# A change to a kernel

A Trainium2 kernel in Tile. Each change is traced through the code before it is run; then its result is given, and at the end why.

## The inputs

From the reference program:

~~~python
D_MODEL = 2048
BATCH = 1
SEQ = 512
DEPTH = 1
N_MIXERS = 4
D_FF = 4 * D_MODEL
NORM_EPS = 1e-6
FNET_GROUPS = 8
FNET_GC = D_MODEL // FNET_GROUPS
CONV_WIDTH = 31
GRID_W = 64
NA_HEADS = 16
NA_HEAD_DIM = D_MODEL // NA_HEADS
NA_WIN_H = 8
NA_WIN_W = 16
NA_QCOLS = 16
NA_KBAND = 2 * NA_WIN_W
S5_GC = 16
S5_GROUPS = D_MODEL // S5_GC
S5_STATE = 64
kernel_name = "hybrid_fnet_conformer_natten_s5_encoder"
~~~

The reference program's inputs, by name, type and shape:

~~~text
x: float32 [1, 512, 2048]
mix_norm: float32 [1, 2048]
fnet_w: float32 [1, 2048, 2048]
fnet_b: float32 [1, 2048]
conv_w_in: float32 [0, 2048, 4096]
conv_b_in: float32 [0, 4096]
conv_w_dw: float32 [0, 31, 2048]
conv_b_dw: float32 [0, 2048]
conv_ln_g: float32 [0, 2048]
conv_ln_b: float32 [0, 2048]
conv_w_out: float32 [0, 2048, 2048]
conv_b_out: float32 [0, 2048]
na_w_qkv: float32 [0, 2048, 6144]
na_q_gain: float32 [0, 128]
na_k_gain: float32 [0, 128]
na_rpb: float32 [0, 16, 15, 31]
na_w_o: float32 [0, 2048, 2048]
s5_w_in: float32 [0, 2048, 2048]
s5_a_re: float32 [0, 2, 128, 64]
s5_a_im: float32 [0, 2, 128, 64]
s5_log_dt: float32 [0, 2, 128]
s5_b_re: float32 [0, 2, 128, 64, 16]
s5_b_im: float32 [0, 2, 128, 64, 16]
s5_c_re: float32 [0, 2, 128, 16, 64]
s5_c_im: float32 [0, 2, 128, 16, 64]
s5_d: float32 [0, 128, 16]
s5_w_glu: float32 [0, 2048, 4096]
mlp_norm: float32 [1, 2048]
mlp_w1: float32 [1, 2048, 8192]
mlp_w2: float32 [1, 8192, 2048]
~~~

## The kernel

This version passes the check below.

~~~python
from contextlib import ExitStack
import numpy as np
import concourse.bass as bass
import concourse.tile as tile
from concourse import mybir
from concourse._compat import with_exitstack
F32 = mybir.dt.float32
F32R = mybir.dt.float32r
AF = mybir.ActivationFunctionType
ALU = mybir.AluOpType
P = 128
S = 512
D = 2048
DFF = 8192
G = 8
GC = D // G
EPS = 1e-6
NP = 258
NQ = 256
NT = P + 2 + P
NF = D // P
NE = 8
ZR = 40
POOL_ADDS = (0, 1, 2, 4, 6, 8, 10, 12)
AHEAD = 3
ORDERED = (mybir.EngineType.PE, mybir.EngineType.Activation, mybir.EngineType.DVE, mybir.EngineType.Pool)
ORTHO = 1.0 / float(np.sqrt(S * GC))
_A = np.arange(128)
_B = np.r_[128, 255:128:-1]
_GROUPS = np.arange(G)[:, None] * GC
_COLS = (_GROUPS[:, :, None] + np.stack([_A, _B])[None]).ravel()
_HALF = np.arange(128)
_FIRST = np.r_[_HALF, 128, 256 - _HALF[1:]]
_ORDER = np.r_[_FIRST, S - _FIRST[1:], 256]
_C1 = [("cc", P + 1), ("ss", P - 1)]
_C2 = [("tab", 4 * NT), ("zq", 1), ("sx", 1)]
_C3 = [("ex", G * P), ("ones", P)]
def _offsets(parts):
    off, at = {}, 0
    for name, n in parts:
        off[name] = at
        at += n
    return off, at
def _constants():
    c = np.arange(P)
    odd = (c % 2).astype(np.float64)
    cc = np.cos(2 * np.pi * ((c[:, None] * c[None, :]) % GC) / GC)
    cc[0] = 1 - odd
    cc[:, 0] = 1 - odd
    ss = np.sin(2 * np.pi * ((c[:, None] * c[None, :]) % GC) / GC)
    c1 = [cc, odd[:, None], ss[:, 1:]]
    kp = np.r_[_HALF, 128, 0]
    kq = np.r_[128, _HALF[1:]]
    tabs = []
    for t in range(4):
        n = _ORDER.reshape(2, P, 2)[t // 2, :, t % 2, None]
        tabs += [np.cos(2 * np.pi * ((n * kp) % S) / S) * ORTHO, np.sin(2 * np.pi * ((n * kq) % S) / S) * ORTHO]
    zq = np.ones((P, 1))
    zq[0] = 0.0
    sx = np.where((np.arange(P)[:, None] % 16) < G, 1.0, -1.0)
    c2 = [*tabs, zq, sx]
    ex = np.zeros((P, G, P))
    for g in range(G):
        ex[g, g] = odd
        ex[32 + g, g] = odd
    c3 = [ex.reshape(P, G * P), np.ones((P, P))]
    return [np.concatenate(v, 1).astype(np.float32) for v in (c1, c2, c3)]
@with_exitstack
def fnet_mlp_kernel(ctx: ExitStack, tc, xt, xz, g1t, g2t, bt, wl, wx, w1, w2, c1, c2, c3, out):
    nc = tc.nc
    small = ctx.enter_context(tc.tile_pool(name="small", bufs=1))
    wraw = ctx.enter_context(tc.tile_pool(name="wraw", bufs=3))
    wspl = ctx.enter_context(tc.tile_pool(name="wspl", bufs=2))
    tmp = ctx.enter_context(tc.tile_pool(name="tmp", bufs=2))
    ps = ctx.enter_context(tc.tile_pool(name="ps", bufs=8, space=bass.MemoryType.PSUM))
    keep = ctx.enter_context(tc.tile_pool(name="keep", bufs=1))
    def f32(t):
        return t.bitcast(F32)
    def bank():
        return ps.tile([P, 512], F32, name="ps")
    def load_w(src):
        raw = wraw.tile([P, D], F32, name="raw", tag="raw")
        nc.sync.dma_start(out=raw, in_=src)
        return raw
    def w_tiles():
        hi = wspl.tile([P, D], F32R, name="w_hi", tag="w_hi")
        lo = wspl.tile([P, D], F32R, name="w_lo", tag="w_lo")
        return hi, lo
    def split_w(raw, hi=None, lo=None):
        if hi is None:
            hi, lo = w_tiles()
        nc.scalar.copy(out=hi, in_=raw)
        nc.vector.tensor_tensor(out=lo, in0=raw, in1=f32(hi), op=ALU.subtract)
        return hi, lo
    def mm3(out_ps, l_hi, l_lo, r_hi, r_lo, start, stop):
        nc.tensor.matmul(out_ps, l_hi, r_hi, start=start, stop=False)
        nc.tensor.matmul(out_ps, l_hi, r_lo, start=False, stop=False)
        nc.tensor.matmul(out_ps, l_lo, r_hi, start=False, stop=stop)
    def rsqrt(pool, v, shape, tag):
        sq = pool.tile(shape, F32, name=f"sq_{tag}")
        nc.scalar.activation(out=sq, in_=v, func=AF.Sqrt)
        y = pool.tile(shape, F32, name=f"y_{tag}")
        nc.vector.reciprocal(out=y, in_=sq)
        t = pool.tile(shape, F32, name=f"t_{tag}")
        nc.vector.tensor_tensor(out=t, in0=y, in1=y, op=ALU.mult)
        nc.vector.tensor_tensor(out=t, in0=t, in1=v, op=ALU.mult)
        nc.vector.tensor_scalar(out=t, in0=t, scalar1=-0.5, scalar2=1.5, op0=ALU.mult, op1=ALU.add)
        r = pool.tile(shape, F32, name=f"r_{tag}")
        nc.vector.tensor_tensor(out=r, in0=y, in1=t, op=ALU.mult)
        return r
    def in_program_order(first):
        info = mybir.DependencyInfo(mybir.DependencyClass.NoSync, mybir.DependencyReason.DATA)
        ahead = {}
        for ins in nc.cur_bb.bb.instructions[first:]:
            if ins.engine in ORDERED:
                if ins.engine in ahead:
                    tc.add_manual_dep(ins, ahead[ins.engine], info, reason="program order")
                ahead[ins.engine] = ins.name
    start = len(nc.cur_bb.bb.instructions)
    warm = small.tile([P, 1], F32, name="warm")
    nc.vector.memset(warm, 1.0)
    nc.scalar.activation(out=warm, in_=warm, func=AF.Sqrt)
    g1_sb = small.tile([P, NF], F32, name="g1_sb")
    g2_sb = small.tile([P, NF], F32, name="g2_sb")
    b_sb = small.tile([P, NF], F32, name="b_sb")
    ones = small.tile([P, 2], F32, name="ones")
    ones_r = small.tile([P, P], F32R, name="ones_r")
    pq = tc.alloc_tile_pool(name="pq", bufs=1, side="right")
    p_hi = [pq.tile([P, NP], F32R, name=f"p_hi{g}") for g in range(G)]
    p_lo = [pq.tile([P, NP], F32R, name=f"p_lo{g}") for g in range(G)]
    q_hi = [pq.tile([P, NQ], F32R, name=f"q_hi{g}") for g in range(G)]
    q_lo = [pq.tile([P, NQ], F32R, name=f"q_lo{g}") for g in range(G)]
    xs = pq.tile([P, NP], F32R, name="xs")
    wxs = pq.tile([P, D], F32R, name="wxs")
    ph = tc.alloc_tile_pool(name="ph", bufs=1, side="right")
    ph2 = tc.alloc_tile_pool(name="ph2", bufs=2, side="right")
    o1, n1 = _offsets(_C1)
    o2, n2 = _offsets(_C2)
    o3, n3 = _offsets(_C3)
    c1_sb = ph.tile([P, n1], F32, name="c1_sb")
    c2_sb = ph.tile([P, n2], F32, name="c2_sb")
    ex_r = ph.tile([P, G * P], F32R, name="ex_r")
    x1 = [keep.tile([P, S], F32, name=f"x1_{f}") for f in range(NF)]
    xz_sb = ph.tile([P, 2 * S + 2], F32, name="xz_sb")
    z8 = ph.tile([P, S], F32R, name="z8")
    wx_raw = wraw.tile([P, D], F32, name="wx_raw", tag="raw")
    nc.scalar.dma_start(out=c1_sb, in_=c1)
    nc.scalar.dma_start(out=g1_sb, in_=g1t)
    nc.scalar.dma_start(out=xz_sb[0:ZR], in_=xz)
    for f in range(NF):
        nc.sync.dma_start(out=x1[f], in_=xt[f * P:(f + 1) * P, :])
    nc.vector.memset(f32(ex_r), 0.0)
    nc.vector.memset(f32(z8), 0.0)
    nc.vector.memset(ones, 1.0)
    nc.vector.memset(wx_raw, 0.0)
    nc.gpsimd.dma_start(out=ex_r[0:ZR], in_=c3[0:ZR, o3["ex"]:o3["ex"] + G * P])
    for t in [*p_hi, *p_lo, xs]:
        nc.gpsimd.memset(f32(t)[:, 257:NP], 0.0)
    nc.sync.dma_start(out=c2_sb, in_=c2)
    for o in (0, 32, 64):
        nc.sync.dma_start(out=wx_raw[o:o + 2 * G, :], in_=wx)
    ccx = c1_sb[:, o1["cc"]:o1["cc"] + P + 1]
    ssx = c1_sb[:, o1["ss"]:o1["ss"] + P - 1]
    tab = c2_sb[:, o2["tab"]:o2["tab"] + 4 * NT]
    zq = c2_sb[:, o2["zq"]:o2["zq"] + 1]
    sx = c2_sb[:, o2["sx"]:o2["sx"] + 1]
    def chunk(v, t):
        return v.rearrange("p (h k q) -> p h q k", h=2, q=2)[:, t // 2, t % 2]
    H = D // 2
    raw = ph.tile([P, G, 4, 256], F32, name="raw")
    acc = tmp.tile([P, 2, S], F32, name="acc", tag="tmp")
    squared = {}
    def square(f):
        sq = ph2.tile([P, S], F32, name="sq", tag="s", bufs=4)
        nc.scalar.activation(out=sq, in_=x1[f], func=AF.Square)
        squared[f] = sq
        part = int(f not in POOL_ADDS)
        eng = nc.vector if part else nc.gpsimd
        mine = [i for i in range(NF) if (i not in POOL_ADDS) == part]
        if f == mine[1]:
            eng.tensor_tensor(out=acc[:, part], in0=squared[mine[0]], in1=sq, op=ALU.add)
        elif f > mine[1]:
            eng.tensor_tensor(out=acc[:, part], in0=acc[:, part], in1=sq, op=ALU.add)
    def fold_channels(g):
        xa, xb = x1[2 * g], x1[2 * g + 1]
        s = ph2.tile([P, S], F32, name="s", tag="s", bufs=4)
        ee = ph2.tile([P, S], F32, name="ee")
        oo = ph2.tile([P, S], F32, name="oo")
        ga = g1_sb[:, 2 * g:2 * g + 1]
        nc.scalar.mul(out=s, in_=xb, mul=g1_sb[:, 2 * g + 1:2 * g + 2])
        nc.vector.scalar_tensor_tensor(out=oo, in0=xa, scalar=ga, in1=s, op0=ALU.mult, op1=ALU.subtract)
        nc.vector.scalar_tensor_tensor(out=ee, in0=xa, scalar=ga, in1=s, op0=ALU.mult, op1=ALU.add)
        return ee, oo
    def selfpaired():
        z0, z1 = xz_sb[0:ZR, 0:S], xz_sb[0:ZR, S:2 * S]
        zh = ph2.tile([P, S], F32R, name="zh", tag="s", bufs=4)
        nc.scalar.mul(out=z1, in_=z1, mul=xz_sb[0:ZR, 2 * S + 1:2 * S + 2])
        nc.vector.scalar_tensor_tensor(
            out=z0, in0=z0, scalar=xz_sb[0:ZR, 2 * S:2 * S + 1], in1=z1, op0=ALU.mult, op1=ALU.subtract
        )
        nc.scalar.copy(out=zh[32:ZR], in_=z0[32:ZR])
        nc.vector.tensor_tensor(out=z8[32:ZR], in0=z0[32:ZR], in1=f32(zh)[32:ZR], op=ALU.subtract)
        nc.scalar.copy(out=z8[0:G], in_=z0[0:G])
    def channel_dft(g, ee, oo):
        banks = [bank(), bank()]
        for t in range(4):
            o = (t % 2) * 256 + P + 1
            nc.tensor.matmul(banks[t // 2][:, o:o + P - 1], chunk(oo, t), ssx, start=True, stop=True)
        for t in range(4):
            o = (t % 2) * 256
            pb = banks[t // 2]
            nc.tensor.matmul(pb[:, o:o + P + 1], chunk(ee, t), ccx, start=True, stop=False)
            nc.tensor.matmul(pb[:, o:o + P], chunk(z8, t), ex_r[:, g * P:(g + 1) * P], start=False, stop=True)
        return banks
    def keep_raw(g, banks):
        for h, copy in enumerate((nc.vector.tensor_copy, nc.scalar.copy)):
            copy(out=raw[:, g, 2 * h:2 * h + 2], in_=banks[h].rearrange("p (t k) -> p t k", t=2))
    def square_sums():
        vp = bank()[:, :8]
        for t in range(4):
            for part in range(2):
                nc.tensor.matmul(
                    vp[:, 2 * t:2 * t + 2], chunk(acc[:, part], t), ones, start=part == 0, stop=part == 1
                )
        return vp
    def scale_tables(vp, f):
        mv = ph.tile([P, 4], F32, name="mv")
        nc.vector.tensor_scalar(
            out=mv, in0=vp.rearrange("p (t k) -> p t k", k=2)[:, :, 0], scalar1=1.0 / D, scalar2=EPS,
            op0=ALU.mult, op1=ALU.add,
        )
        folded[f] = fold(f)
        r1 = rsqrt(ph, mv, [P, 4], "r1")
        for t in range(4):
            ts = tab[:, t * NT:(t + 1) * NT]
            nc.vector.tensor_scalar(out=ts, in0=ts, scalar1=r1[:, t:t + 1], scalar2=None, op0=ALU.mult)
    def parity_products(lhs, lo, width):
        bk = bank()
        outs = bk[:, 0:width], bk[:, width:2 * width]
        for odd in (1, 0):
            for t in (odd, 3 - odd):
                nc.tensor.matmul(outs[odd], lhs(t), tab[:, t * NT + lo:t * NT + lo + width], start=t < 2, stop=t >= 2)
        return outs
    def cos_columns(even, odd):
        full = ph2.tile([P, NP], F32, name="full", tag="ee")
        nc.vector.tensor_tensor(out=full[:, 0:P], in0=even[:, 0:P], in1=odd[:, 0:P], op=ALU.add)
        nc.vector.tensor_tensor(out=full[:, P + 1:256], in0=even[:, 1:P], in1=odd[:, 1:P], op=ALU.subtract)
        nc.vector.tensor_tensor(
            out=full[:, P:257:P], in0=even[:, P:P + 2], in1=odd[:, P:P + 2], op=ALU.subtract
        )
        return full[:, :257]
    def sin_columns(even, odd):
        full = ph2.tile([P, NP], F32, name="full", tag="oo")
        nc.vector.tensor_tensor(out=full[:, 0:P], in0=odd, in1=even, op=ALU.add)
        nc.vector.tensor_tensor(out=full[:, P:256], in0=odd, in1=even, op=ALU.subtract)
        return full[:, :256]
    def odd_columns(odd_ps):
        odd = ph2.tile([P, P + 2], F32, name="odd", tag="s", bufs=4)[:, :odd_ps.shape[1]]
        nc.scalar.copy(out=odd, in_=odd_ps)
        return odd
    def position_dft(g):
        cp = parity_products(lambda t: raw[:, g, t, 0:P], 0, P + 2)
        sp = parity_products(lambda t: raw[:, g, t, P:], P + 2, P)
        return cp, sp
    def position_columns(cp, sp):
        c_odd, s_odd = odd_columns(cp[1]), odd_columns(sp[1])
        return cos_columns(cp[0], c_odd), sin_columns(sp[0], s_odd)
    def position_split(g, fp, fq):
        nc.scalar.copy(out=p_hi[g][:, :257], in_=fp)
        nc.scalar.mul(out=q_hi[g], in_=fq, mul=zq)
        nc.vector.tensor_tensor(out=p_lo[g][:, :257], in0=fp, in1=f32(p_hi[g])[:, :257], op=ALU.subtract)
        nc.vector.scalar_tensor_tensor(out=q_lo[g], in0=fq, scalar=zq, in1=f32(q_hi[g]), op0=ALU.mult, op1=ALU.subtract)
    def split_wx():
        nc.scalar.copy(out=wxs, in_=wx_raw)
        nc.gpsimd.tensor_tensor(out=wxs[64:128], in0=wx_raw[64:128], in1=f32(wxs)[64:128], op=ALU.subtract)
    def fold(f):
        if f >= NF:
            raw_w = load_w(w1[f - NF])
            return raw_w[:, :H], raw_w[:, H:]
        raw_w = load_w(wl[f])
        fw = tmp.tile([P, H], F32, name="fold", tag="tmp")
        nc.vector.tensor_tensor(out=fw, in0=raw_w[:, :H], in1=raw_w[:, H:], op=ALU.add)
        nc.vector.tensor_tensor(out=raw_w[:, :H], in0=raw_w[:, :H], in1=raw_w[:, H:], op=ALU.subtract)
        return fw, raw_w[:, :H]
    def split_high(f, src):
        hi, lo = w_tiles()
        w = src[0].shape[1]
        for i, part in enumerate(src):
            nc.scalar.copy(out=hi[:, i * w:(i + 1) * w], in_=part)
        return hi, lo
    def split_low(src, hi, lo, i):
        w = src[0].shape[1]
        cs = slice(i * w, (i + 1) * w)
        nc.vector.tensor_tensor(out=lo[:, cs], in0=src[i], in1=f32(hi[:, cs]), op=ALU.subtract)
    channels = {}
    pending = {}
    def emit_dft(g):
        pending[g] = channel_dft(g, *channels.pop(g))
    for g in range(G):
        square(2 * g)
        channels[g] = fold_channels(g)
        square(2 * g + 1)
        if g == 0:
            selfpaired()
        if g >= AHEAD:
            keep_raw(g - AHEAD, pending.pop(g - AHEAD))
        if g == G - 1:
            vp = square_sums()
        emit_dft(g)
    nc.gpsimd.dma_start(out=ones_r, in_=c3[:, o3["ones"]:o3["ones"] + P])
    folded = {}
    scale_tables(vp, 0)
    for g in sorted(pending):
        keep_raw(g, pending.pop(g))
    w_split = {}
    banks_f = (bank(), bank())
    def linear_p(f, gs, mp):
        hi, lo = w_split[f]
        for g in gs:
            cs = slice(g * P, (g + 1) * P)
            mm3(mp[:, :NP], hi[:, cs], lo[:, cs], p_hi[g], p_lo[g], g == 0, False)
    def linear_x(f, mp):
        nc.tensor.matmul(mp[:, :NP], wxs[:, f * P:(f + 1) * P], xs, start=False, stop=True)
    def linear_q(f, gs, mq):
        hi, lo = w_split[f]
        for g in gs:
            cs = slice(H + g * P, H + (g + 1) * P)
            mm3(mq[:, :NQ], hi[:, cs], lo[:, cs], q_hi[g], q_lo[g], g == 0, g == G - 1)
    mp, mq = banks_f
    xcol = ph.tile([P, 4, 16, G], F32, name="xcol")
    src = raw[:, :, :, P].rearrange("p g t -> p t g").unsqueeze(2)
    nc.vector.tensor_copy(out=xcol, in_=src.broadcast_to([P, 4, 16, G]))
    even, odd = parity_products(lambda t: xcol[:, t].rearrange("p a b -> p (a b)"), 0, P + 2)
    pend = {g: position_dft(g) for g in range(2)}
    cols = {}
    for g in range(G + 1):
        if g < G:
            cols[g] = position_columns(*pend.pop(g))
        if g == 0:
            w_split[0] = split_high(0, folded[0])
            for i in range(2):
                split_low(folded[0], *w_split[0], i)
        if g == 0:
            full = cos_columns(even, odd_columns(odd))
            nc.scalar.mul(out=xs[:, :257], in_=full, mul=sx)
            nc.vector.scalar_tensor_tensor(
                out=xs[32:64, :257], in0=full[32:64], scalar=sx[32:64], in1=f32(xs)[32:64, :257], op0=ALU.mult, op1=ALU.subtract
            )
        if g == 2:
            folded[1] = fold(1)
        if g == 4:
            w_split[1] = split_high(1, folded[1])
        if g == 5:
            for i in range(2):
                split_low(folded[1], *w_split[1], i)
        if g == 6:
            split_wx()
        if g:
            position_split(g - 1, *cols.pop(g - 1))
        if g + 2 < G:
            pend[g + 2] = position_dft(g + 2)
        if g:
            linear_p(0, [g - 1], mp)
            linear_q(0, [g - 1], mq)
    linear_x(0, mp)
    nc.sync.dma_start(out=g2_sb, in_=g2t)
    nc.sync.dma_start(out=b_sb, in_=bt)
    ph2.release()
    ph.release()
    hp_pool = ctx.enter_context(tc.tile_pool(name="hs", bufs=1))
    h_hi = [hp_pool.tile([P, S], F32R, name=f"h_hi{f}") for f in range(NF)]
    h_lo = [hp_pool.tile([P, S], F32R, name=f"h_lo{f}") for f in range(NF)]
    sqacc = hp_pool.tile([P, S], F32, name="sqacc")
    def evacuate(f, mp, mq):
        bf = b_sb[:, f:f + 1]
        xx = x1[f]
        both = bass.AP(tensor=mp.tensor, offset=mp.offset, ap=[mp.ap[0], (1, 2), (1, 256)])
        xv = xx.rearrange("p (t k) -> p t k", t=2)
        yield nc.vector.scalar_tensor_tensor(out=xv, in0=both, scalar=bf, in1=xv, op0=ALU.add, op1=ALU.add)
        yield nc.vector.tensor_tensor(out=xx[:, 1:256], in0=xx[:, 1:256], in1=mq[:, 1:256], op=ALU.subtract)
        yield nc.vector.tensor_tensor(out=xx[:, 256:511], in0=xx[:, 256:511], in1=mq[:, 1:256], op=ALU.add)
        yield nc.scalar.mul(out=h_hi[f], in_=xx, mul=g2_sb[:, f:f + 1])
    folded[2] = fold(2)
    for f in range(NF):
        if f:
            mp, mq = bank(), bank()
            linear_p(f, range(G), mp)
            linear_x(f, mp)
            linear_q(f, range(G), mq)
        n = f + 2
        w_split[n] = split_high(n, folded[n])
        ev = evacuate(f, mp, mq)
        next(ev)
        split_low(folded[n], *w_split[n], 0)
        next(ev)
        split_low(folded[n], *w_split[n], 1)
        for _ in ev:
            pass
        if f + 3 < NF + 2:
            folded[f + 3] = fold(f + 3)
    pq.release()
    for f in range(NF):
        nc.vector.scalar_tensor_tensor(
            out=h_lo[f], in0=x1[f], scalar=g2_sb[:, f:f + 1], in1=f32(h_hi[f]), op0=ALU.mult, op1=ALU.subtract
        )
    waiting = [bank(), bank()]
    for j in range(2):
        hi, lo = w_split[NF + j]
        for f in range(NF):
            cs = slice(f * P, (f + 1) * P)
            nc.tensor.matmul(waiting[j], hi[:, cs], h_hi[f], start=f == 0, stop=False)
            nc.tensor.matmul(waiting[j], lo[:, cs], h_hi[f], start=False, stop=False)
    for j in range(2):
        hi = w_split[NF + j][0]
        for f in range(NF):
            nc.tensor.matmul(waiting[j], hi[:, f * P:(f + 1) * P], h_lo[f], start=False, stop=f == NF - 1)
    in_program_order(start)
    ml = ctx.enter_context(tc.tile_pool(name="ml", bufs=1, side="right"))
    def mlp_norm_scale():
        sq = tmp.tile([P, 2, S], F32R, name="sq", tag="tmp")
        sq_hi, sq_lo = sq[:, 0], sq[:, 1]
        nc.scalar.copy(out=sq_hi, in_=sqacc)
        nc.vector.tensor_tensor(out=sq_lo, in0=sqacc, in1=f32(sq_hi), op=ALU.subtract)
        rp = bank()
        nc.tensor.matmul(rp, ones_r, sq_hi, start=True, stop=False)
        nc.tensor.matmul(rp, ones_r, sq_lo, start=False, stop=True)
        v = sqacc
        nc.vector.tensor_scalar(out=v, in0=rp, scalar1=1.0 / D, scalar2=EPS, op0=ALU.mult, op1=ALU.add)
        return rsqrt(ml, v, [P, S], "r2")
    for f in range(NF):
        if f == 0:
            nc.scalar.activation(out=sqacc, in_=x1[f], func=AF.Square)
        else:
            sqf = tmp.tile([P, 2, S], F32, name="sqf", tag="tmp")[:, 0]
            nc.scalar.activation(out=sqf, in_=x1[f], func=AF.Square)
            nc.vector.tensor_tensor(out=sqacc, in0=sqacc, in1=sqf, op=ALU.add)
    def mlp1_matmuls(j):
        hi, lo = split_w(load_w(w1[j]))
        hp = bank()
        for f in range(NF):
            cs = slice(f * P, (f + 1) * P)
            mm3(hp, hi[:, cs], lo[:, cs], h_hi[f], h_lo[f], f == 0, f == NF - 1)
        return hp
    a_hi = [None] * 8
    a_lo = [None] * 8
    def mlp1_activation(jj, hp, r2):
        ra = tmp.tile([P, 2, S], F32, name="ra", tag="tmp")
        rel, act = ra[:, 0], ra[:, 1]
        nc.vector.scalar_tensor_tensor(out=rel, in0=hp, scalar=0.0, in1=r2, op0=ALU.max, op1=ALU.mult)
        nc.vector.tensor_tensor(out=act, in0=rel, in1=rel, op=ALU.mult)
        a_hi[jj] = ml.tile([P, S], F32R, name=f"a_hi{jj}")
        a_lo[jj] = ml.tile([P, S], F32R, name=f"a_lo{jj}")
        nc.scalar.copy(out=a_hi[jj], in_=act)
        nc.vector.tensor_tensor(out=a_lo[jj], in0=act, in1=f32(a_hi[jj]), op=ALU.subtract)
    r2 = None
    for e in range(NE):
        for jj in range(8):
            if e or jj >= len(waiting):
                hp = mlp1_matmuls(e * 8 + jj)
                if r2 is None:
                    waiting.append(hp)
                    r2 = mlp_norm_scale()
                    for i, hp in enumerate(waiting):
                        mlp1_activation(i, hp, r2)
                else:
                    mlp1_activation(jj, hp, r2)
        for dp in range(8):
            hi, lo = split_w(load_w(w2[e * 8 + dp]))
            yp = [bank(), bank()]
            last = e == NE - 1 and dp == 7
            order = [(k, u) for u in range(2) for k in range(8)] if last else [(k, u) for k in range(8) for u in range(2)]
            for k, u in order:
                cs = slice(k * 256 + u * P, k * 256 + (u + 1) * P)
                mm3(yp[u], hi[:, cs], lo[:, cs], a_hi[k], a_lo[k], k == 0, k == 7)
            for u in range(2):
                d = dp * 2 + u
                nc.vector.tensor_tensor(out=x1[d], in0=x1[d], in1=yp[u], op=ALU.add)
                if e == NE - 1:
                    nc.sync.dma_start(out=out[d * P:(d + 1) * P, :], in_=x1[d])
def kernel(**inputs):
    import concourse.bacc as bacc
    from concourse.bass_utils import run_bass_kernel_spmd
    x = np.asarray(inputs["x"])[0]
    wf = np.asarray(inputs["fnet_w"])[0][:, _COLS]
    w1 = np.asarray(inputs["mlp_w1"])[0][_COLS]
    w2 = np.asarray(inputs["mlp_w2"])[0][:, _COLS]
    g1 = np.asarray(inputs["mix_norm"])[0]
    xt = x.T[:, _ORDER]
    wf4 = wf.reshape(G, GC, NF, P)
    c1, c2, c3 = _constants()
    xz = np.zeros((ZR, 2 * S + 2), x.dtype)
    for o in (0, 32):
        xz[o:o + G] = np.concatenate([xt[0::GC], xt[128::GC], g1[0::GC, None], g1[128::GC, None]], 1)
    arrays = {
        "xt": xt[_COLS],
        "xz": xz,
        "g1t": g1[_COLS].reshape(NF, P).T,
        "g2t": np.asarray(inputs["mlp_norm"])[0][_COLS].reshape(NF, P).T,
        "bt": np.asarray(inputs["fnet_b"])[0][_COLS].reshape(NF, P).T,
        "wl": np.stack([wf4[:, _A], wf4[:, _B]]).transpose(3, 2, 0, 1, 4).reshape(NF, P, D),
        "wx": np.concatenate([wf[0::GC], wf[128::GC]]),
        "w1": w1.reshape(NF, P, DFF // P, P).transpose(2, 1, 0, 3).reshape(DFF // P, P, D),
        "w2": w2.reshape(NE, 8, P, 8, 256).transpose(0, 3, 2, 1, 4).reshape(NE * 8, P, D),
        "c1": c1,
        "c2": c2,
        "c3": c3,
    }
    arrays = {f"in_{k}": np.ascontiguousarray(v) for k, v in arrays.items()}
    nc = bacc.Bacc("TRN2", target_bir_lowering=False, num_devices=1)
    args = [
        nc.dram_tensor(k, v.shape, mybir.dt.from_np(v.dtype), kind="ExternalInput").ap()
        for k, v in arrays.items()
    ]
    args.append(nc.dram_tensor("out_0", (D, S), F32, kind="ExternalOutput").ap())
    with tile.TileContext(nc) as tc:
        fnet_mlp_kernel(tc, *args)
    res = run_bass_kernel_spmd(nc, [arrays], core_ids=[0]).results[0]["out_0"]
    full = np.empty((S, D), np.float32)
    full[np.ix_(_ORDER, _COLS)] = res.T
    return full[None]
~~~

## The check

Each version is built for the chip and then run in the instruction-level simulator with its race detector on. The run must end, and the outputs must be finite and agree with the reference within bounds. A version can fail by a data race, a semaphore race, a deadlock, NaN or inf, wrong values, a read of memory that it has not written, or a refusal by the build. The simulator fills memory that was never written with NaN and refuses most reads of bytes that still belong to an earlier tile. Tile gives a tile its slot at its first write; tiles of one tag take their slots in the order in which the code first writes them, while other ready work may be reordered; a deadlock over slots is found when the kernel is built. The race detector takes semaphore waits and drains, with what follows from them, as order. Queue order serves between TensorE's matmuls and transposes, except in the row-tile case below; on another engine it does not order a compute instruction's write after an earlier compute instruction's read, whatever the distance. It also counts as data races, when nothing orders them, two engines on one PSUM bank and 32-partition quadrant, reads included; two matmuls from different row tiles of one tiling mode into one bank and quadrant; and two Pool instructions in which different Q7 cores both read or both write the same 16 partitions, the cores being counted from each operand's start partition. A wait on an engine's compute instruction covers its earlier compute instructions. Most reads of SBUF or PSUM bytes last written under another tensor's name are refused, padding included.

## Change 1, to the kernel above

~~~diff
--- before.py
+++ after.py
@@ -22,7 +22,11 @@
 NE = 8
 ZR = 40
 POOL_ADDS = (0, 1, 2, 4, 6, 8, 10, 12)
-AHEAD = 3
+AHEAD = 2
+WARM = 22
+EARLY = (6,)
+PACE = 2
+RAW_V = (1, 3)
 ORDERED = (mybir.EngineType.PE, mybir.EngineType.Activation, mybir.EngineType.DVE, mybir.EngineType.Pool)
 ORTHO = 1.0 / float(np.sqrt(S * GC))
 _A = np.arange(128)
@@ -120,6 +124,11 @@
     warm = small.tile([P, 1], F32, name="warm")
     nc.vector.memset(warm, 1.0)
     nc.scalar.activation(out=warm, in_=warm, func=AF.Sqrt)
+    idle = small.tile([P, P], F32, name="idle")
+    nc.vector.memset(idle, 0.0)
+    idle_ps = bank()
+    for _ in range(WARM):
+        nc.tensor.matmul(idle_ps[:, :P], idle, idle, start=True, stop=True)
     g1_sb = small.tile([P, NF], F32, name="g1_sb")
     g2_sb = small.tile([P, NF], F32, name="g2_sb")
     b_sb = small.tile([P, NF], F32, name="b_sb")
@@ -144,9 +153,9 @@
     xz_sb = ph.tile([P, 2 * S + 2], F32, name="xz_sb")
     z8 = ph.tile([P, S], F32R, name="z8")
     wx_raw = wraw.tile([P, D], F32, name="wx_raw", tag="raw")
-    nc.scalar.dma_start(out=c1_sb, in_=c1)
     nc.scalar.dma_start(out=g1_sb, in_=g1t)
     nc.scalar.dma_start(out=xz_sb[0:ZR], in_=xz)
+    nc.scalar.dma_start(out=c1_sb, in_=c1)
     for f in range(NF):
         nc.sync.dma_start(out=x1[f], in_=xt[f * P:(f + 1) * P, :])
     nc.vector.memset(f32(ex_r), 0.0)
@@ -171,19 +180,19 @@
     acc = tmp.tile([P, 2, S], F32, name="acc", tag="tmp")
     squared = {}
     def square(f):
-        sq = ph2.tile([P, S], F32, name="sq", tag="s", bufs=4)
-        nc.scalar.activation(out=sq, in_=x1[f], func=AF.Square)
-        squared[f] = sq
+        squared[f] = ph2.tile([P, S], F32, name="sq", tag="sq", bufs=3)
+        nc.scalar.activation(out=squared[f], in_=x1[f], func=AF.Square)
+    def add_square(f):
         part = int(f not in POOL_ADDS)
         eng = nc.vector if part else nc.gpsimd
         mine = [i for i in range(NF) if (i not in POOL_ADDS) == part]
         if f == mine[1]:
-            eng.tensor_tensor(out=acc[:, part], in0=squared[mine[0]], in1=sq, op=ALU.add)
+            eng.tensor_tensor(out=acc[:, part], in0=squared[mine[0]], in1=squared[f], op=ALU.add)
         elif f > mine[1]:
-            eng.tensor_tensor(out=acc[:, part], in0=acc[:, part], in1=sq, op=ALU.add)
+            eng.tensor_tensor(out=acc[:, part], in0=acc[:, part], in1=squared[f], op=ALU.add)
     def fold_channels(g):
         xa, xb = x1[2 * g], x1[2 * g + 1]
-        s = ph2.tile([P, S], F32, name="s", tag="s", bufs=4)
+        s = ph2.tile([P, S], F32, name="s", tag="s")
         ee = ph2.tile([P, S], F32, name="ee")
         oo = ph2.tile([P, S], F32, name="oo")
         ga = g1_sb[:, 2 * g:2 * g + 1]
@@ -193,14 +202,12 @@
         return ee, oo
     def selfpaired():
         z0, z1 = xz_sb[0:ZR, 0:S], xz_sb[0:ZR, S:2 * S]
-        zh = ph2.tile([P, S], F32R, name="zh", tag="s", bufs=4)
         nc.scalar.mul(out=z1, in_=z1, mul=xz_sb[0:ZR, 2 * S + 1:2 * S + 2])
         nc.vector.scalar_tensor_tensor(
             out=z0, in0=z0, scalar=xz_sb[0:ZR, 2 * S:2 * S + 1], in1=z1, op0=ALU.mult, op1=ALU.subtract
         )
-        nc.scalar.copy(out=zh[32:ZR], in_=z0[32:ZR])
-        nc.vector.tensor_tensor(out=z8[32:ZR], in0=z0[32:ZR], in1=f32(zh)[32:ZR], op=ALU.subtract)
-        nc.scalar.copy(out=z8[0:G], in_=z0[0:G])
+        nc.scalar.copy(out=z8[0:ZR], in_=z0)
+        nc.vector.tensor_tensor(out=z8[32:ZR], in0=z0[32:ZR], in1=f32(z8)[32:ZR], op=ALU.subtract)
     def channel_dft(g, ee, oo):
         banks = [bank(), bank()]
         for t in range(4):
@@ -213,7 +220,8 @@
             nc.tensor.matmul(pb[:, o:o + P], chunk(z8, t), ex_r[:, g * P:(g + 1) * P], start=False, stop=True)
         return banks
     def keep_raw(g, banks):
-        for h, copy in enumerate((nc.vector.tensor_copy, nc.scalar.copy)):
+        for h in range(2):
+            copy = nc.vector.tensor_copy if h == 0 and g in RAW_V else nc.scalar.copy
             copy(out=raw[:, g, 2 * h:2 * h + 2], in_=banks[h].rearrange("p (t k) -> p t k", t=2))
     def square_sums():
         vp = bank()[:, :8]
@@ -231,9 +239,12 @@
         )
         folded[f] = fold(f)
         r1 = rsqrt(ph, mv, [P, 4], "r1")
-        for t in range(4):
+        for t in (1, 0, 2, 3):
             ts = tab[:, t * NT:(t + 1) * NT]
-            nc.vector.tensor_scalar(out=ts, in0=ts, scalar1=r1[:, t:t + 1], scalar2=None, op0=ALU.mult)
+            if t % 3:
+                nc.vector.tensor_scalar(out=ts, in0=ts, scalar1=r1[:, t:t + 1], scalar2=None, op0=ALU.mult)
+            else:
+                nc.scalar.mul(out=ts, in_=ts, mul=r1[:, t:t + 1])
     def parity_products(lhs, lo, width):
         bk = bank()
         outs = bk[:, 0:width], bk[:, width:2 * width]
@@ -255,7 +266,7 @@
         nc.vector.tensor_tensor(out=full[:, P:256], in0=odd, in1=even, op=ALU.subtract)
         return full[:, :256]
     def odd_columns(odd_ps):
-        odd = ph2.tile([P, P + 2], F32, name="odd", tag="s", bufs=4)[:, :odd_ps.shape[1]]
+        odd = ph2.tile([P, P + 2], F32, name="odd", tag="sq", bufs=3)[:, :odd_ps.shape[1]]
         nc.scalar.copy(out=odd, in_=odd_ps)
         return odd
     def position_dft(g):
@@ -275,7 +286,7 @@
         nc.gpsimd.tensor_tensor(out=wxs[64:128], in0=wx_raw[64:128], in1=f32(wxs)[64:128], op=ALU.subtract)
     def fold(f):
         if f >= NF:
-            raw_w = load_w(w1[f - NF])
+            raw_w = load_w(w1[f - NF + len(EARLY)])
             return raw_w[:, :H], raw_w[:, H:]
         raw_w = load_w(wl[f])
         fw = tmp.tile([P, H], F32, name="fold", tag="tmp")
@@ -297,16 +308,22 @@
     def emit_dft(g):
         pending[g] = channel_dft(g, *channels.pop(g))
     for g in range(G):
-        square(2 * g)
+        if g == 0:
+            square(0)
         channels[g] = fold_channels(g)
-        square(2 * g + 1)
         if g == 0:
             selfpaired()
+        else:
+            add_square(2 * g - 2)
+            add_square(2 * g - 1)
+            square(2 * g)
+        square(2 * g + 1)
         if g >= AHEAD:
             keep_raw(g - AHEAD, pending.pop(g - AHEAD))
-        if g == G - 1:
-            vp = square_sums()
         emit_dft(g)
+    add_square(NF - 2)
+    add_square(NF - 1)
+    vp = square_sums()
     nc.gpsimd.dma_start(out=ones_r, in_=c3[:, o3["ones"]:o3["ones"] + P])
     folded = {}
     scale_tables(vp, 0)
@@ -329,18 +346,18 @@
     mp, mq = banks_f
     xcol = ph.tile([P, 4, 16, G], F32, name="xcol")
     src = raw[:, :, :, P].rearrange("p g t -> p t g").unsqueeze(2)
-    nc.vector.tensor_copy(out=xcol, in_=src.broadcast_to([P, 4, 16, G]))
-    even, odd = parity_products(lambda t: xcol[:, t].rearrange("p a b -> p (a b)"), 0, P + 2)
     pend = {g: position_dft(g) for g in range(2)}
+    w_split[0] = split_high(0, folded[0])
     cols = {}
     for g in range(G + 1):
         if g < G:
             cols[g] = position_columns(*pend.pop(g))
         if g == 0:
-            w_split[0] = split_high(0, folded[0])
+            nc.vector.tensor_copy(out=xcol, in_=src.broadcast_to([P, 4, 16, G]))
+            even, odd = parity_products(lambda t: xcol[:, t].rearrange("p a b -> p (a b)"), 0, P + 2)
             for i in range(2):
                 split_low(folded[0], *w_split[0], i)
-        if g == 0:
+        if g == 3:
             full = cos_columns(even, odd_columns(odd))
             nc.scalar.mul(out=xs[:, :257], in_=full, mul=sx)
             nc.vector.scalar_tensor_tensor(
@@ -369,8 +386,17 @@
     ph.release()
     hp_pool = ctx.enter_context(tc.tile_pool(name="hs", bufs=1))
     h_hi = [hp_pool.tile([P, S], F32R, name=f"h_hi{f}") for f in range(NF)]
-    h_lo = [hp_pool.tile([P, S], F32R, name=f"h_lo{f}") for f in range(NF)]
     sqacc = hp_pool.tile([P, S], F32, name="sqacc")
+    early = tc.alloc_tile_pool(name="early", bufs=1)
+    w_early = {}
+    hp_early = {}
+    todo = []
+    def early_products(n):
+        for _ in range(min(n, len(todo))):
+            j, f = todo.pop(0)
+            cs = slice(f * P, (f + 1) * P)
+            nc.tensor.matmul(hp_early[j], w_early[j][0][:, cs], h_hi[f], start=f == 0, stop=False)
+            nc.tensor.matmul(hp_early[j], w_early[j][1][:, cs], h_hi[f], start=False, stop=False)
     def evacuate(f, mp, mq):
         bf = b_sb[:, f:f + 1]
         xx = x1[f]
@@ -387,6 +413,7 @@
             linear_p(f, range(G), mp)
             linear_x(f, mp)
             linear_q(f, range(G), mq)
+            early_products(PACE)
         n = f + 2
         w_split[n] = split_high(n, folded[n])
         ev = evacuate(f, mp, mq)
@@ -396,26 +423,41 @@
         split_low(folded[n], *w_split[n], 1)
         for _ in ev:
             pass
+        if f in EARLY:
+            j = EARLY.index(f)
+            hi_j = early.tile([P, D], F32R, name=f"e_hi{j}")
+            lo_j = early.tile([P, D], F32R, name=f"e_lo{j}")
+            w_early[j] = split_w(load_w(w1[j]), hi_j, lo_j)
+            hp_early[j] = bank()
+            todo += [(j, i) for i in range(f)]
+        todo += [(j, f) for j in w_early]
         if f + 3 < NF + 2:
             folded[f + 3] = fold(f + 3)
     pq.release()
+    hl_pool = ctx.enter_context(tc.tile_pool(name="hl", bufs=1, side="right"))
+    h_lo = [hl_pool.tile([P, S], F32R, name=f"h_lo{f}") for f in range(NF)]
     for f in range(NF):
         nc.vector.scalar_tensor_tensor(
             out=h_lo[f], in0=x1[f], scalar=g2_sb[:, f:f + 1], in1=f32(h_hi[f]), op0=ALU.mult, op1=ALU.subtract
         )
-    waiting = [bank(), bank()]
+    early_products(len(todo))
+    waiting = [*hp_early.values()]
+    w_hi = [w_early[j][0] for j in range(len(EARLY))]
     for j in range(2):
         hi, lo = w_split[NF + j]
+        hp = bank()
         for f in range(NF):
             cs = slice(f * P, (f + 1) * P)
-            nc.tensor.matmul(waiting[j], hi[:, cs], h_hi[f], start=f == 0, stop=False)
-            nc.tensor.matmul(waiting[j], lo[:, cs], h_hi[f], start=False, stop=False)
-    for j in range(2):
-        hi = w_split[NF + j][0]
+            nc.tensor.matmul(hp, hi[:, cs], h_hi[f], start=f == 0, stop=False)
+            nc.tensor.matmul(hp, lo[:, cs], h_hi[f], start=False, stop=False)
+        waiting.append(hp)
+        w_hi.append(hi)
+    for hp, hi in zip(waiting, w_hi):
         for f in range(NF):
-            nc.tensor.matmul(waiting[j], hi[:, f * P:(f + 1) * P], h_lo[f], start=False, stop=f == NF - 1)
+            nc.tensor.matmul(hp, hi[:, f * P:(f + 1) * P], h_lo[f], start=False, stop=f == NF - 1)
+    early.release()
     in_program_order(start)
-    ml = ctx.enter_context(tc.tile_pool(name="ml", bufs=1, side="right"))
+    ml = ctx.enter_context(tc.tile_pool(name="ml", bufs=1))
     def mlp_norm_scale():
         sq = tmp.tile([P, 2, S], F32R, name="sq", tag="tmp")
         sq_hi, sq_lo = sq[:, 0], sq[:, 1]
~~~

### Trace

**Step 1. The diff, hunk by hunk.**
- Constants: `AHEAD` goes 3 to 2; `WARM`, `EARLY`, `PACE`, `RAW_V` are new.
- Warm-up: `idle` in `small`, `idle_ps` in tag `ps`, 22 matmuls.
- DMA order on ACT: `c1_sb` moves last.
- `square` splits into `square` and `add_square`, tag `sq` with 3 slots; tag `s` drops from 4 slots to 2.
- `selfpaired` drops `zh` and writes `z8[0:ZR]`, then rows 32 to 39 in place.
- `keep_raw` picks its copy engine by `RAW_V`; `scale_tables` puts t = 0 and 3 on ACT.
- `odd_columns` moves to tag `sq`.
- `fold` shifts the `w1` index by `len(EARLY)`.
- Channel loop reordered; `square_sums` comes after it.
- Position loop: `xcol` and `even, odd` move into g == 0; the `cos_columns` for `xs` moves from g == 0 to g == 3.
- `h_lo` moves to pool `hl`; pool `early` holds two 8 KiB tiles; early products are interleaved.
- Tail: `waiting` has three banks; `ml` moves to the left side.

**Step 2. Warm-up.** `nc.vector.memset(idle, 0.0)` writes all 128×128 words before the matmuls read them. Each matmul is fp32, N = 128, inside one bank, with `start=True, stop=True`. Nobody reads `idle_ps`, so its bank frees after the last matmul. All are full-array TensorE instructions in queue order. Closed.

**Step 3. Do three `sq` slots suffice in the channel loop?** Pool's list is 0,1,2,4,6,8,10,12; DVE's is 3,5,7,9,11,13,14,15. sq0, sq1, sq2 take A, B, C.
- g = 1: `add_square(0)` does nothing, `add_square(1)` reads sq0 and sq1, then square(2) takes C and square(3) takes A, already readable-out by program order.
- g = 2: `add_square(2)` reads C, `add_square(3)` does nothing, square(4) takes B, square(5) takes C.
- g = 3: `add_square(4)` reads B; `add_square(5)` reads sq3 in A and sq5 in C; then square(6) takes a freed slot.
- g = 7: adds 12 and 13 precede squares 14 and 15, and adds 14 and 15 follow the loop.

Every reader that frees a slot is coded before the next writer, so no cycle arises.

**Step 4. `selfpaired`.** z0 rows 8 to 31 are zeros from `xz = np.zeros`, and the scalar columns there are zero too, so `z8[0:ZR]` gets zeros in those rows. Rows 32 to 39 become z0 minus the rounded value, elementwise in place; the matching `ex` rows 32+g take the low part. The values match the earlier form. The two DVE SBUF inputs both start at partition 32.

**Step 5. PSUM count.** With `AHEAD = 2`, at most two groups stay pending plus the new one: keep_raw(g-2) comes before emit_dft(g), so at most four banks are held. `square_sums` adds one. In the position loop: mp, mq, one for `even, odd`, and two pairs of pend make 2 + 1 + 4 = 7 of 8 banks. Holding `even, odd` until g == 3 still fits.

**Step 6. Tag `ee` across the position loop.** `ph2` is `bufs=2`, and `cos_columns` allocates `name="full", tag="ee"` with no override, so `ee` has two slots. Does the moved call at g == 3 find one?
- g = 0: cols[0] writes one `ee` tile. No split yet (`if g:`).
- g = 1: cols[1] takes the second. `position_split(0, ...)` then reads and frees cols[0].
- g = 2: cols[2] takes the freed slot; `position_split(1, ...)` frees cols[1].
- g = 3: `cols[g] = position_columns(*pend.pop(g))` takes that slot for cols[3]. Now cols[2] and cols[3] hold both.
- Still g = 3: `full = cos_columns(even, odd_columns(odd))` wants a third `ee` tile. Its first write is the DVE add into `full[:, 0:P]`.

The readers of cols[2]'s `fp` are in `position_split(2)`, coded below this block: an ACT copy to `p_hi` and the DVE subtract to `p_lo`. cols[3] is read only by `position_split(3)` at g = 4. In the old code, g == 0 held only cols[0], leaving the second slot.

**Step 7. Can the scheduler hoist `position_split(2)` ahead of the blocked write?** `in_program_order(start)` adds `tc.add_manual_dep(ins, ahead[ins.engine], ...)` from each ordered-engine instruction to its predecessor on that engine, with DVE in `ORDERED`. The p_lo subtract therefore depends through the DVE chain on the add into the third `full`. That add needs a slot released by the same subtract. The subtract lies on DVE, not `nc.any`. `in_program_order` covers these instructions, since it is called after the tail. The cycle is closed: `full` write → slot release of cols[2] → p_lo(2) → `full` write. No alternative slot exists.

**Step 8. Does a space refusal come sooner?** Bytes per partition at the widest point, with `ph` and `ph2` open:
- left: small 1228, wraw 24576, wspl 32768, tmp 8192, keep 32768, total 99532.
- pq: 16512 + 16384 + 1032 + 8192 = 42120.
- ph: 1024 + 4136 + 4096 + 4104 + 2048 + 32768 + 80 + 2048 = 50304.
- ph2: sq 6144, s 4096, ee 4096, oo 4096 = 18432.

The sum is 210388, against about 208 KiB: about 2,400 spare. Padding to 32 bytes costs around 600, so it fits. Later, left 99532 + h_hi and sqacc 34816 + ml 40960 + hl 32768 = 208076, which also fits.

**Step 9. Remaining places.** `early` is released after `hp` pool was opened on the same side, so it is topmost on the left; `hl` takes the right after `pq.release()`. The w1 index: early is j = 0 via `load_w(w1[j])`, and `fold(16)`, `fold(17)` load w1[1], w1[2], matching `waiting` order. Early todo gets f = 0..5 at f == 6, then f = 6 onward, and `start=f == 0` comes first. Each early product reads an `h_hi` written by an earlier `evacuate`. The scaled tables on ACT take a [P,1] scale, which is legal.

**Step 10. Weighing.** The slot cycle on `ee` at g == 3 exists on every schedule, because the program-order edges and the two-slot pool are both fixed. It should surface when the kernel is built, before any simulated value. No space, race or value fault was found ahead of it. The forecast is a deadlock over slots.

Verdict before the run: it deadlocks (chance of passing: 3 in 100).

### Result

The version deadlocked.

~~~text
DeadlockException: Deadlock detected!
Tile raw_802 (needed by I-803, InstDMACopy from kernel.py::87) is waiting for a slot of tag 'raw' (without tag= or offset=, a tile's tag is its name) of pool 'wraw' (bufs=3); all of that tag's slots are held by raw_573, raw_787, wx_raw_170.
Tile full_611 (needed by I-612, InstTensorTensor from kernel.py::257) is waiting for a slot of tag 'ee' of pool 'ph2' (bufs=2); all of that tag's slots are held by full_566, full_602.
If the tiles on a line above must be live at the same time, raise bufs= for their tag or give some of them another tag.
  line 557, in kernel: with tile.TileContext(nc) as tc:
~~~

## Trying a fix

Step 6 finds this fault and step 7 closes its cycle. `full_611` is the `xs` tile at `g == 3`; `full_566` and `full_602` are those of `cols[2]` and `cols[3]`, filling both `ee` slots. The waiting `raw_802` is weight prefetch behind it. The repair must let `position_split(2)` come first.

~~~diff
--- before.py
+++ after.py
@@ -358,10 +358,4 @@
             for i in range(2):
                 split_low(folded[0], *w_split[0], i)
-        if g == 3:
-            full = cos_columns(even, odd_columns(odd))
-            nc.scalar.mul(out=xs[:, :257], in_=full, mul=sx)
-            nc.vector.scalar_tensor_tensor(
-                out=xs[32:64, :257], in0=full[32:64], scalar=sx[32:64], in1=f32(xs)[32:64, :257], op0=ALU.mult, op1=ALU.subtract
-            )
         if g == 2:
             folded[1] = fold(1)
@@ -375,4 +369,10 @@
         if g:
             position_split(g - 1, *cols.pop(g - 1))
+        if g == 3:
+            full = cos_columns(even, odd_columns(odd))
+            nc.scalar.mul(out=xs[:, :257], in_=full, mul=sx)
+            nc.vector.scalar_tensor_tensor(
+                out=xs[32:64, :257], in0=full[32:64], scalar=sx[32:64], in1=f32(xs)[32:64, :257], op0=ALU.mult, op1=ALU.subtract
+            )
         if g + 2 < G:
             pend[g + 2] = position_dft(g + 2)
~~~

After `position_split(2)` only `cols[3]` holds an `ee` slot, so the `xs` tile gets the other, and its two readers are coded before `cols[4]` asks for it. PSUM stays at seven banks, the `sq` tag has room, and no byte is added. `xs` is still complete before `linear_x(0, mp)`. The `raw` wait should clear once `split_wx` and the splits of `folded[1]` run. The remaining risk is a later fault in the early products or the moved pools. Chance of passing: 88 in 100.

The patched version passed the check.

The run confirms that the slot cycle is gone and that no fault of the check lay behind it; the patched version was not run on a chip. The patch cures the fault. At `g == 3` the `xs` block merely follows the split, and the rest of the change stays. The try's "must" is too strict: a one-slot tile of its own in `ph`, 1032 bytes, for the `full` of the `xs` block would also break the cycle by the code, with the block left before the split; that was not run. Both hunks form one move.

## Why change 1 failed

A tile's first write must wait for a free slot of its tag, so the reader that frees the slot may not be ordered behind that write. Both sides come from the code: `ph2` has `bufs=2`, and `in_program_order(start)` pins the order of each engine in `ORDERED`. Before the change the call stood at `g == 0`, where only cols[0] was live and the second slot was free.

On a chip. The build stops while the instructions are being ordered, so no program exists and nothing reaches a chip.

The trace in hindsight. The forecast was right, and by the right cause: steps 6 and 7 decided it, and the run of the patched version bears them out. Step 5 words its count wrongly: after `keep_raw(g-2)` one group stays pending plus the new one, which is what makes its four banks. Step 8 recounts to 210388 of about 208 KiB, about 2,400 spare, and 208076 later. Step 5's seven banks and step 9's `w1` indices also hold. Step 9 gives the wrong reason for `early`: it is topmost on the left because it was opened after `hp_pool`, not because of when it is released. The trace did not foresee the wait on `raw`, which follows from the first stall. The patched version moves the `xs` block and adds no tile, so its pass settles for the check the doubts about space, `sq` slots and `selfpaired`.

To carry over. When a call is moved to a later trip of a loop whose engine order is pinned, count the live tiles of the tag it allocates at that exact trip, and check whether the reader that frees a slot is coded after the new write.
